# A change to a kernel

A Trainium2 kernel in Tile. Each change is traced through the code before it is run; then its result is given, and at the end why.

## The inputs

From the reference program:

~~~python
D_MODEL = 1024
BATCH = 1
SEQ = 2048
DEPTH = 1
N_MIXERS = 2
MLSTM_HEADS = 4
MLSTM_DK = 128
MLSTM_DV = D_MODEL // MLSTM_HEADS
MLSTM_CHUNK = 128
QK_WIDTH = MLSTM_HEADS * MLSTM_DK
V_WIDTH = MLSTM_HEADS * MLSTM_DV
N_GATE_COLS = 4 * MLSTM_HEADS
MLSTM_IN_WIDTH = 2 * QK_WIDTH + 2 * V_WIDTH + N_GATE_COLS
FORGET_BIAS = 3.0
POOL_WINDOWS = (2, 4, 8, 16)
POOL_GROUPS = len(POOL_WINDOWS)
POOL_GROUP_WIDTH = D_MODEL // POOL_GROUPS
D_FF = 4 * D_MODEL
PLE_DIM = 256
N_MLSTM_LAYERS = (DEPTH + N_MIXERS - 1) // N_MIXERS
N_POOL_LAYERS = DEPTH // N_MIXERS
EPS = 1e-6
kernel_name = 'hybrid_mlstm_pool_encoder'
_drawn_inputs = setup_inputs
def setup_inputs(seed: int = 0) -> dict:
    key = jax.random.key(seed)
    ks = jax.random.split(key, 24)
    def nrm(k, shape, fan_in):
        return jax.random.normal(k, shape, jnp.float32) * (fan_in ** -0.5)
    def gain(k, shape):
        return 1.0 + 0.05 * jax.random.normal(k, shape, jnp.float32)
    nA, nB = N_MLSTM_LAYERS, N_POOL_LAYERS
    gate_base = jnp.array([0.0, FORGET_BIAS, 0.0, FORGET_BIAS], jnp.float32)[None, :, None]
    return {
        'x': jax.random.normal(ks[0], (BATCH, SEQ, D_MODEL), jnp.float32),
        'p': jax.random.normal(ks[1], (DEPTH, BATCH, SEQ, PLE_DIM), jnp.float32),
        'norm_mix': gain(ks[2], (DEPTH, D_MODEL)),
        'norm_mlp': gain(ks[3], (DEPTH, D_MODEL)),
        'norm_ple': gain(ks[4], (DEPTH, D_MODEL)),
        'norm_final': gain(ks[5], (D_MODEL,)),
        'mlstm_w_in': nrm(ks[6], (nA, D_MODEL, MLSTM_IN_WIDTH), D_MODEL),
        'mlstm_b_gates': gate_base + 0.1 * jax.random.normal(ks[7], (nA, 4, MLSTM_HEADS), jnp.float32),
        'mlstm_head_norm': gain(ks[8], (nA, V_WIDTH)),
        'mlstm_w_out': nrm(ks[9], (nA, V_WIDTH, D_MODEL), V_WIDTH),
        'pool_w_in': nrm(ks[10], (nB, D_MODEL, D_MODEL), D_MODEL),
        'pool_w_grp': nrm(ks[11], (nB, POOL_GROUPS, POOL_GROUP_WIDTH, POOL_GROUP_WIDTH), POOL_GROUP_WIDTH),
        'pool_scale': gain(ks[12], (nB, D_MODEL)),
        'pool_w_out': nrm(ks[13], (nB, D_MODEL, D_MODEL), D_MODEL),
        'mlp_w1': nrm(ks[14], (DEPTH, D_MODEL, D_FF), D_MODEL),
        'mlp_w2': nrm(ks[15], (DEPTH, D_FF, D_MODEL), D_FF),
        'ple_w': nrm(ks[16], (DEPTH, PLE_DIM, D_MODEL), PLE_DIM),
        'ple_gate_w': nrm(ks[17], (DEPTH, D_MODEL, D_MODEL), D_MODEL),
        'ple_gate_b': 0.02 * jax.random.normal(ks[18], (DEPTH, D_MODEL), jnp.float32),
    }
def setup_inputs(seed=0):
    import zlib
    import numpy as np
    out = dict(_drawn_inputs(seed))
    spreads = {}
    factors = {'norm_ple': 23.113, 'ple_gate_b': 57.812}
    for name, (base, spread) in spreads.items():
        noise = np.random.default_rng([zlib.crc32(name.encode()), seed]).standard_normal(out[name].shape)
        drawn = base * np.exp(spread * noise) if base else spread * noise
        out[name] = __import__('jax').numpy.asarray(drawn.astype(out[name].dtype))
    for name, factor in factors.items():
        out[name] = (out[name] * factor).astype(out[name].dtype)
    return out
~~~

## The kernel

This version passes the check below. Parts that the changes do not touch are left out, as marked.

~~~python
from contextlib import ExitStack
import concourse.bass as bass
import concourse.tile as tile
from concourse import mybir
from concourse.masks import make_identity
from concourse._compat import with_exitstack
F32 = mybir.dt.float32
F32R = mybir.dt.float32r
AF = mybir.ActivationFunctionType
ALU = mybir.AluOpType
AX = mybir.AxisListType
PSUM = bass.MemoryType.PSUM
DRAM = bass.MemoryType.DRAM
P = 128
S = 2048
D = 1024
KD = D // P
NC = S // P
H = 4
# ... lines 20 to 49 left out
):
    nc = tc.nc
    x, p, out = x[0], p[0, 0], out[0]
    w_in, w_out, w1, w2, ple_w, gate_w = (w[0] for w in (w_in, w_out, w1, w2, ple_w, gate_w))
    const = ctx.enter_context(tc.tile_pool(name="const", bufs=1))
    dram = ctx.enter_context(tc.tile_pool(name="dram", bufs=1, space=DRAM))
    psm = ctx.enter_context(tc.tile_pool(name="psm", bufs=1, space=PSUM))
    sb = ctx.enter_context(tc.tile_pool(name="sb", bufs=1))
    def ps_mm(name):
        return psm.tile([P, 512], F32, tag="mm", bufs=4, name=name)
    def ps_tr(name):
        return psm.tile([P, 512], F32, tag="tr", bufs=3, name=name)
    def ps_s(name):
        return psm.tile([P, 512], F32, tag="s", bufs=1, name=name)
    def Ht(name, shape, dt=F32):
        return sb.tile(shape, dt, tag="H", bufs=NH, name=name)
    def Ot(name, shape, dt=F32):
        return sb.tile(shape, dt, tag="O", bufs=NO, name=name)
    def Xt(name, shape, dt=F32):
        return sb.tile(shape, dt, tag="X", bufs=3, name=name)
    def Ut(name, shape, dt=F32):
        return sb.tile(shape, dt, tag="U", bufs=2, name=name)
    def St(name, shape, dt=F32):
        return sb.tile(shape, dt, tag="S", bufs=6, name=name)
# ... lines 74 to 132 left out
    def split(hi, lo, src, eng=None):
        A.copy(hi, src)
        return behind(lambda: (eng or V).tensor_tensor(lo, src, hi.bitcast(F32), op=ALU.subtract))
# ... lines 136 to 143 left out
    behind.on = False
# ... lines 145 to 163 left out
    def small(nm, bufs=3):
        return sb.tile([P, 8], F32, tag=nm, bufs=bufs, name=nm)
# ... lines 166 to 169 left out
    class Weight:
# ... lines 171 to 173 left out
        def dma(self, tile_=None):
            self.st = (tile_ or Ht)("wst", self.shape)
            at = 0
            for src in self.srcs:
                n = src.shape[-1]
                SP.dma_start(self.st[..., at:at + n], src)
                at += n
        def prep(self, eng=None, gain=None):
            self.hi = Ht("whi", self.shape, F32R)
            self.lo = Ht("wlo", self.shape, F32R)
            if gain is None:
                split(self.hi, self.lo, self.st, eng)
            else:
                A.activation(self.hi, self.st, AF.Copy, scale=gain)
                V.scalar_tensor_tensor(self.lo, self.st, gain, self.hi.bitcast(F32), op0=ALU.mult, op1=ALU.subtract)
            self.st = None
    def cols_w(w, c0, n=P):
        return Weight(w[:, c0:c0 + n].rearrange("(k p) n -> p k n", p=P), [P, KD, n])
    def rows_w(w, r0):
        return Weight(w[r0:r0 + P, :], [P, D])
    class Job:
        def __init__(self, groups, weights=(), side=()):
            self.groups, self.weights, self.side = groups, list(weights), list(side)
            self.ready = False
            self.at = [[] for _ in self.groups]
    def run(jobs):
        def dma(i):
            if i < len(jobs):
                for w in jobs[i].weights:
                    w.dma()
        for i, j in enumerate(jobs):
            if i == 0 and j.ready:
                dma(1)
            elif i == 0:
                dma(0)
                for w in j.weights:
                    w.prep()
                dma(1)
            dma(i + 2)
            nxt = [w.prep for w in jobs[i + 1].weights] if i + 1 < len(jobs) else []
            if any(j.at):
                for i, g in enumerate(j.groups):
                    for f in j.at[i] + (nxt if i == 0 else []) + [g]:
                        f()
            else:
                weave(j.groups, nxt + j.side)
    class Prep:
# ... lines 221 to 226 left out
        def dma(self):
            if self.raw is None:
                self.raw = []
                for j in range(4):
                    t = Ot("raw", [P, D])
                    SP.dma_start(t, self.load(j))
                    self.raw.append(t)
        def square(self, j):
            if j == 0:
                self.ss, self.xs = small("ss"), []
            xs = Ht("xs", [P, D])
# ... lines 238 to 247 left out
        def tr(self, k):
# ... lines 249 to 256 left out
        def dma1(self, j):
            self.raw = self.raw or []
            t = Ot("raw", [P, D])
            SP.dma_start(t, self.load(j))
            self.raw.append(t)
        def norm1(self, j):
            ss = small("ss1")
            xs = Ht("xs", [P, D])
            A.activation(xs, self.raw[j], AF.Square, scale=1.0 / 32.0, accum_out=ss[:, 0:1])
            r = rstd(ss[:, :1], 1)
            for g, sl in rowc["mix"]:
                V.scalar_tensor_tensor(xs[:, sl], self.raw[j][:, sl], r[:, 0:1], g, op0=ALU.mult, op1=ALU.mult)
            self.xs1 = xs
        def tr1(self, j):
# ... lines 271 to 283 left out
            sl = slice(j * P, (j + 1) * P)
            for i in range(2):
                for g4 in range(2):
                    hi, lo = self.pair[g4 * 2 + i]
                    A.copy(hi[:, :, sl], pts[g4][:, i * 256:(i + 1) * 256].rearrange("p (k t) -> p k t", t=P))
                for g4 in range(2):
                    hi, lo = self.pair[g4 * 2 + i]
                    V.tensor_tensor(lo[:, :, sl], pts[g4][:, i * 256:(i + 1) * 256].rearrange("p (k t) -> p k t", t=P),
                                    hi[:, :, sl].bitcast(F32), op=ALU.subtract)
        def steps(self):
            return [self.dma, self.norm] + [lambda k=k: self.tr(k) for k in range(KD)]
# ... lines 295 to 310 left out
    class Early(Prep):
# ... lines 312 to 317 left out
        def norm(self):
            ss = small("sse4")
            junk = Ht("junk", [P, D])
# ... lines 321 to 329 left out
        def get(self, m):
            self.z[m] = shuffled(self.d, m, Ot)
        def tr(self, k):
# ... lines 333 to 342 left out
        def trs(self):
            return [lambda k=k: self.tr(k) for k in range(KD)]
# ... lines 345 to 348 left out
    NF = DFF // P
    NQ = S // 256
    SEVEN = [("A11", "B11", 0), ("A12", "B21", 2), ("S2", "T2", 0), ("S1", "T1", 1), ("S3", "T3", 0),
             ("S4", "B22", 1), ("A22", "T4", 0)]
    sub_, add_ = ALU.subtract, ALU.add
    def products(A_, B_, n, after):
# ... lines 355 to 366 left out
        return [product(i, *s) for i, s in enumerate(SEVEN)]
    def inner(A_, B_, n, after):
# ... lines 369 to 380 left out
        return [product(i, *s) for i, s in enumerate(SEVEN)]
# ... lines 382 to 389 left out
    class Left:
        def __init__(self, n):
            self.n, self.ops = n, {}
        def preps(self, eng, eng2=None):
# ... lines 394 to 400 left out
            def s12():
                alloc()
                (r1, r2), s = self.r, self.s[0]
                eng.tensor_tensor(s[:, 0], r1[:, :, P:], r2[:, :, P:], op=add_)
                eng.tensor_tensor(s[:, 1], s[:, 0], r1[:, :, :P], op=sub_)
            def s34():
                (r1, r2), s = self.r, self.s
                eng2.tensor_tensor(s[1][:, 0], r1[:, :, :P], r1[:, :, P:], op=sub_)
                eng2.tensor_tensor(s[1][:, 1], r2[:, :, :P], s[0][:, 1], op=sub_)
            def op(names, src, cut):
                def f():
                    t = src()
                    hl = hi_lo(t.shape)
                    split(hl[0], hl[1], t)
                    for i, nm in enumerate(names):
# ... lines 416 to 425 left out
    class LeftW(Left):
        def __init__(self, w, c0):
            super().__init__(4)
            self.w, self.c0 = w, c0
        def dma(self):
            self.r = []
            for j in range(2):
                t = Ot("wst", [P, 4, 256])
                SP.dma_start(t, self.w[j * 512:j * 512 + 512, self.c0:self.c0 + 256].rearrange("(k p) n -> p k n", p=P))
                self.r.append(t)
    class Right1:
        def __init__(self):
            self.z, self.ops, self.due = {}, {}, {}
        def split(self, nm):
            for m in range(2):
                self.split1(nm, m)
        def split1(self, nm, m):
            hl = hi_lo([P, 2, 512])
            self.due[nm, m] = split(hl[0], hl[1], self.z[nm, m])
# ... lines 445 to 455 left out
    class Inner(Right1):
# ... lines 457 to 463 left out
        def split(self, nm, tile_=Ht):
            t = tile_("op", [P, 2, 2, 256], F32R)
            self.due[nm] = split(t[:, 0], t[:, 1], self.y[nm])
            self.ops[nm] = t
# ... lines 468 to 471 left out
    class Job7:
        def __init__(self, left, B_, n, after, prep=None):
            self.left, self.groups = left, products(left, B_, n, after)
            self.prep = left.preps(V) if prep is None else prep
            self.side, self.post = [], [[] for _ in self.groups]
    def run7(jobs, deep=None, ahead=0):
        def dma(i):
            if i < len(jobs):
                jobs[i].left.dma()
        for i, j in enumerate(jobs):
# ... lines 482 to 487 left out
            nxt = jobs[i + 1].prep if i + 1 < len(jobs) else []
# ... lines 489 to 494 left out
            weave([both(g, p_) for g, p_ in zip(j.groups, j.post)], nxt + j.side)
    gt = {}
    def feat_group(w, pr, evac, c0, bank=ps_mm):
        def f():
# ... lines 499 to 501 left out
            evac(pr.order(ps), c0)
# ... lines 503 to 508 left out
    def k_shuffle(t, h, c0):
        for m in range(2):
            if h == 0:
                kty[c0, m] = Ht("y", [P, 8, H, 32])
            y = kty[c0, m]
            V.transpose(y[:, :, h, :], t[:, 2 * m:2 * m + 2].rearrange("p c (b i) -> p (c b) i", i=32))
            if h == H - 1:
                for a in range(4):
                    (G if c0 >= 8 else SP).dma_start(kt_d[(c0 + 2 * m) * P:(c0 + 2 * m + 2) * P, a].rearrange("(b i) e -> i b e", i=32),
                                y[32 * a:32 * a + 32].rearrange("i b h j -> i b (h j)"))
                del kty[c0, m]
    def kq_evac(qk, h):
        def f(ps, c0):
# ... lines 522 to 527 left out
            store(c0, kq_d[c0:c0 + 4, :, qk, h, :].rearrange("c p t -> p c t"), t)
            if qk == 0:
                k_shuffle(t, h, c0)
        return f
    def o_evac(j):
        def f(ps, c0):
# ... lines 534 to 536 left out
            store(c0, og_d[c0:c0 + 4, :, j, :].rearrange("c p t -> p c t"), t)
        return f
    def slab_job(prs, blk, col, evac, banks=(ps_mm, ps_mm)):
        w = cols_w(w_in, col)
        return Job([feat_group(w, prs[s], evac, blk * 8 + s * 4, banks[s]) for s in range(2)], [w])
# ... lines 542 to 544 left out
    def v_evac(dst, blk, h, ps):
# ... lines 546 to 559 left out
        else:
            for i, x_ in enumerate((hi, lo)):
                store(blk * 8, dst[..., i, h:h + n, :], x_.bitcast(F32))
    def v_groups(prs, blk, c0, n, ws, nk):
        gate = c0 + n == D
        def group(tt):
            first = blk == 1 and c0 == 0 and tt == 0
            pr, sl = prs[tt // 4], slice((tt % 4) * P, (tt % 4 + 1) * P)
            ps1 = []
            def high():
                ps = ps_mm("psv")[:, :n]
                ps1.append(ps)
                for k in range(KD):
                    for xk in (pr.hi, pr.lo):
                        TE.matmul(ps, xk[k][:, sl], ws[k // nk].hi[:, k % nk], start=k == 0 and xk is pr.hi, stop=False)
            def f():
                ps = ps1[0] if first else ps_mm("psv")[:, :n + 16 * gate]
                if first:
                    for k in range(KD):
                        TE.matmul(ps, pr.hi[k][:, sl], ws[k // nk].lo[:, k % nk], start=False, stop=k == KD - 1)
                else:
                    for k in range(KD):
                        w = ws[k // nk]
                        mm3(ps, pr.hi[k][:, sl], pr.lo[k][:, sl], w.hi[:, k % nk], w.lo[:, k % nk],
                            k == 0, k == KD - 1)
                v_evac(pr.rows(v_d, blk * 8 + tt), blk, c0 // DV, ps[:, :n])
# ... lines 586 to 591 left out
    def w_rows(k0, k1, c0, n):
        return w_in[k0 * P:k1 * P, c0:c0 + n].rearrange("(k p) n -> p k n", p=P)
    def v_jobs(prs, blk):
        wa = [Weight(w_rows(k, k + 2, VC, 512), [P, 2, 512]) for k in range(0, KD, 2)]
        wb = [Weight(w_rows(k, k + 4, VC + 512, 256), [P, 4, 256]) for k in range(0, KD, 4)]
        wc = [Weight([w_rows(k, min(k + 3, KD), c0, n) for c0, n in ((VC + 768, 256), (GC, 16))],
                     [P, min(3, KD - k), 272]) for k in range(0, KD, 3)]
        b, c = v_groups(prs, blk, 512, 256, wb, 4), v_groups(prs, blk, 768, 256, wc, 3)
        return Job(v_groups(prs, blk, 0, 512, wa, 2), wa), Job(c + b, wc + wb)
# ... lines 601 to 635 left out
        I, F = z(4), z(5)
# ... lines 637 to 655 left out
        V.tensor_tensor(g, I, b, op=ALU.subtract)
# ... lines 657 to 736 left out
    def bwd_steps(c):
        s = {}
        def load():
            s["kt"] = kt_load(c, Ot)
# ... lines 741 to 743 left out
        def two():
            cbw["C"] = state_update(cbw.get("C"), s["wk"], s["vx"], 1, c)
            r = [Ht(nm, [P, H, DVX], F32R) for nm in ("Chi", "Clo")]
            split(r[0], r[1], cbw["C"])
# ... lines 748 to 751 left out
    class TokensA(Right1):
# ... lines 753 to 760 left out
        def make(self, m):
            s = {}
            def new(nm):
                s[nm] = Ot("z", [P, 2, 512])
            def store(nm):
                G.dma_start(ta_d[int(nm[1]) - 1, m], s[nm])
            def t1():
                new("T1")
                for i in range(2):
                    t, (h2, l2), (h1, l1) = s["T1"][:, i], self.parts("B12", 2 * m + i), self.parts("B11", 2 * m + i)
# ... lines 771 to 774 left out
                store("T1")
            def less(nm, a, b):
                def f():
                    new(nm)
                    for i in range(2):
                        t = s[nm][:, i]
                        if a[0] == "T":
                            for n_, x_ in enumerate(self.parts(b, 2 * m + i)):
                                V.tensor_tensor(t, s[a][:, i] if n_ == 0 else t, x_.bitcast(F32), op=sub_)
# ... lines 784 to 789 left out
            return [t1, less("T2", "B22", "T1"), less("T3", "T2", "B11"), less("T4", "B21", "T2")]
        def zload(self, nm):
            for m in range(2):
                self.z[nm, m] = Ot("z", [P, 2, 512])
# ... lines 794 to 816 left out
    def kq_pair(B_, blk, qk, hp):
        yy = {}
        def finish(t, i, l):
            h, c0 = 2 * hp + i, blk * 8 + 4 * l
            t = t.rearrange("p (c t) -> p c t", c=4)
            SP.dma_start(kq_d[c0:c0 + 4, :, qk, h, :].rearrange("c p t -> p c t"), t)
# ... lines 823 to 830 left out
            if yy[l][1] == 2:
                for m in range(2):
                    for a in range(4):
                        G.dma_start(kt_d[(c0 + 2 * m) * P:(c0 + 2 * m + 2) * P, a, 64 * hp:64 * hp + 64].rearrange("(b i) e -> i b e", i=32),
                                    y[32 * a:32 * a + 32, m].rearrange("i b h j -> i b (h j)"))
        return pair_job(B_, blk, (QC if qk else KC) + hp * 256, finish, None if qk else DK ** -0.5)
    def o_pair(B_, blk, jp):
        def finish(t, i, l):
            j, c0 = 2 * jp + i, blk * 8 + 4 * l
            act(t, t, AF.Sigmoid)
            V.tensor_scalar_mul(t, t, gains["hn"][:, j:j + 1])
            SP.dma_start(og_d[c0:c0 + 4, :, j, :].rearrange("c p t -> p c t"), t.rearrange("p (c t) -> p c t", c=4))
        return pair_job(B_, blk, OC + jp * 256, finish)
    wo = [rows_w(w_out, k * P) for k in range(KD)]
    class Chunk:
        Cf = Cs = None
        ss, nss = None, H
        def __init__(self, c):
# ... lines 849 to 859 stand in the diff
            self.vx = v_load(c)
            self.kt = kt_load(c)
            self.cb = None
            if c < NC - 1:
                self.cb = [Ht(nm, [P, H, DVX], F32R) for nm in ("Chi", "Clo")]
                for i in range(2):
                    G.dma_start(self.cb[i], cb_d[c, :, i].bitcast(F32R))
        def dma2(self):
            c = self.c
            self.og = Ot("og", [P, KD, P])
            SP.dma_start(self.og, og_d[c])
            self.xt = Ot("xt", [P, D])
            SP.dma_start(self.xt, x[c * P:(c + 1) * P, :])
        def scores(self):
            self.pS = ps_s("pS")
            for h in range(H):
                TE.matmul(self.pS[:, h * P:(h + 1) * P], self.kq[:, 0, h], self.kq[:, 1, h], start=True, stop=True)
        def pre(self):
            for d in range(2):
                G.tensor_tensor(self.ib[:, d], self.kq[:, 1], self.ib[:, d], op=ALU.mult)
        def exp(self, j):
            d, h = divmod(j, H)
            i = d * 64 + h * NC + self.c
            act(self.mb[:, d, h], self.mb[:, d, h], AF.Exp, bias=gcol[:, i:i + 1])
            if h == H - 1:
                sgn = 1 if d == 0 else -1
                G.affine_select(out=self.mb[:, d], in_=self.mb[:, d], pattern=[[0, H], [sgn, P]],
                                compare_op=ALU.is_ge, fill=0.0, base=0, channel_multiplier=-sgn)
        def weights(self):
            for d in range(2):
                V.tensor_tensor(self.mb[:, d], self.pS.rearrange("p (h t) -> p h t", h=H), self.mb[:, d], op=ALU.mult)
        def weights2(self):
            self.pT = [Ht("pTh", [P, 2, H, P], F32R), Ht("pTl", [P, 2, H, P], F32R)]
            for d in range(2):
                A.copy(self.pT[0][:, d], self.mb[:, d])
            for d in range(2):
                V.tensor_tensor(self.pT[1][:, d], self.mb[:, d], self.pT[0][:, d].bitcast(F32), op=ALU.subtract)
            self.nt = [None, None]
        def q_split(self):
            self.qs = [Ht("qsh", [P, 2, H, P], F32R), Ht("qsl", [P, 2, H, P], F32R)]
            split(self.qs[0], self.qs[1], self.ib, G)
# ... lines 901 to 928 left out
        def norm(self):
# ... lines 930 to 934 left out
            fs = [[lambda h=h, a=a: A.activation(a, a, AF.Copy, scale=rd[:, h:h + 1]),
                   lambda h=h, a=a, b=b: V.scalar_tensor_tensor(a, b, rd[:, H + h:H + h + 1], a, op0=ALU.mult, op1=ALU.add),
                   lambda h=h, a=a: A.activation(jk[:, h], a, AF.Square, scale=1.0 / 16.0, accum_out=ss[:, h:h + 1])]
                  for h, (a, b) in enumerate(zip(fwd, bwd))]
# ... lines 939 to 954 left out
        def tr_split(self, g4):
# ... lines 956 to 959 left out
            split(self.hi[:, ks], self.lo[:, ks], self.og[:, ks], V)
# ... lines 961 to 967 left out
        def out_mm(self, n):
            ps = self.po[n] = ps_mm("pso")
            sl = slice(n * 512, (n + 1) * 512)
            for k in range(KD):
                mm3(ps, self.hi[:, k], self.lo[:, k], wo[k].hi[:, sl], wo[k].lo[:, sl], k == 0, k == KD - 1)
        def out_add(self, n):
            sl = slice(n * 512, (n + 1) * 512)
            V.tensor_tensor(self.xt[:, sl], self.po.pop(n), self.xt[:, sl], op=ALU.add)
# ... lines 976 to 980 left out
    class Left2(Left):
        def __init__(self, q, p0, n):
            super().__init__(n)
            self.q, self.p0 = q, p0
        def dma(self):
            n, p0 = self.n, self.p0
            if n > 2:
                self.r = []
                for c in range(2):
                    t = Ht("hst", [P, n, 256])
                    SP.dma_start(t, hid_d[self.q, :, c, p0:p0 + n])
                    self.r.append(t)
            else:
                t = Ht("hst", [P, 2, n, 256])
                self.r = [t[:, 0], t[:, 1]]
                SP.dma_start(t, hid_d[self.q, :, :, p0:p0 + n])
    class Right2:
        def __init__(self, p):
            self.p, self.ops = p, {}
        def dma(self, tile_=Ht):
            self.r = []
            for j in range(2):
                t = tile_("wst", [P, 2, 512])
                SP.dma_start(t, w2[(2 * self.p + j) * P:(2 * self.p + j + 1) * P, :].rearrange("p (l n) -> p l n", l=2))
                self.r.append(t)
        def preps(self):
            def t12():
                self.t = [Ht("ta", [P, 2, 512])]
                (r1, r2), t = self.r, self.t
                V.tensor_tensor(t[0][:, 0], r1[:, 1], r1[:, 0], op=sub_)
                V.tensor_tensor(t[0][:, 1], r2[:, 1], t[0][:, 0], op=sub_)
            def t34():
                self.t.append(Ht("ta", [P, 2, 512]))
                (r1, r2), t = self.r, self.t
                V.tensor_tensor(t[1][:, 0], r2[:, 1], r1[:, 1], op=sub_)
                V.tensor_tensor(t[1][:, 1], r2[:, 0], t[0][:, 1], op=sub_)
            def op(names, src):
                def f():
                    t = src()
                    hl = hi_lo(t.shape)
                    split(hl[0], hl[1], t)
                    for i, nm in enumerate(names):
                        self.ops[nm] = tuple(x[:, i] if len(names) > 1 else x for x in hl)
                return f
            return [t12, op(["B11"], lambda: self.r[0][:, 0]), t34, op(["B21", "B22"], lambda: self.r[1]),
                    op(["T1", "T2"], lambda: self.t[0]), op(["T3", "T4"], lambda: self.t[1])]
# ... lines 1027 to 1031 left out
    class Tokens0(Right1):
# ... lines 1033 to 1036 left out
        def steps(self, t):
            s = {}
            def load():
                s["raw"] = Ot("raw", [P, D])
                SP.dma_start(s["raw"], h1_d[t])
            def square(chunk):
                chunk.ss, chunk.nss = small("ssh"), H + 1
                A.activation(Ht("xs", [P, D]), s["raw"], AF.Square, scale=1.0 / 32.0, accum_out=chunk.ss[:, H:H + 1])
            def norm(chunk):
                s["xs"] = Ht("xs", [P, D])
                V.scalar_tensor_tensor(s["xs"], s["raw"], chunk.rh[:, H:H + 1], rowc["mlp"], op0=ALU.mult, op1=ALU.mult)
            def tr():
                z = Ot("zt", [P, KD, P])
# ... lines 1050 to 1055 left out
                sl = slice((t % 4) * P, (t % 4 + 1) * P)
                SP.dma_start(x0_d[t // 4, :, :, sl].rearrange("k p t -> p k t"), z)
            return [load, square, norm, tr]
# ... lines 1059 to 1065 left out
        def sums(self, nm):
            z = self.z
            for m in range(2):
                if nm in ("T3", "T2"):
                    z[nm, m] = Ht("z", [P, 2, 512])
                    V.tensor_tensor(z[nm, m], z["B22", m], z["B12" if nm == "T3" else "T1", m], op=sub_)
                elif nm == "T1":
                    z["T1", m] = z["B12", m]
                    V.tensor_tensor(z["T1", m], z["T1", m], z["B11", m], op=sub_)
# ... lines 1075 to 1077 left out
    class Early_row(Early):
        def dma(self):
            self.raw = []
            for j in range(4):
                t = (Ot if j < 3 else Ht)("raw", [P, D])
                SP.dma_start(t, self.load(j))
                self.raw.append(t)
# ... lines 1085 to 1088 left out
        def sq(self, j):
            if j == 0:
                self.ss, self.junk = small("sse4"), Ht("junk", [P, D])
# ... lines 1092 to 1096 left out
    class Tokens1(Right1):
# ... lines 1098 to 1102 left out
        def at(self, nm, m, tile_=Ht):
            return shuffled(self.e[int(nm[2]) - 1].d, 2 * (int(nm[1]) - 1) + m, tile_)
        def sums(self, m):
            s = {}
            def load():
                for nm in ("B12", "B22", "B11", "B21"):
                    s[nm] = self.at(nm, m, Ht if nm == "B21" else Ot)
# ... lines 1110 to 1118 left out
        def zload(self, nm):
            for m, tile_ in enumerate((Ot, Ht)):
# ... lines 1121 to 1125 left out
    class Left1(LeftW):
# ... lines 1127 to 1132 left out
        def steps(self):
# ... lines 1134 to 1136 left out
            def op(names, src, cut):
                def f():
                    t = src()
                    hl = hi_lo(t.shape)
                    e = split(hl[0], hl[1], t)
                    for i, nm in enumerate(names):
# ... lines 1143 to 1145 left out
            def s12():
                self.s = [Ht("sa", [P, 2, n, P])]
                (r1, r2), s_ = self.r, self.s[0]
                V.tensor_tensor(s_[:, 0], r1[:, :, P:], r2[:, :, P:], op=add_)
                V.tensor_tensor(s_[:, 1], s_[:, 0], r1[:, :, :P], op=sub_)
            def s34():
                self.s.append(Ht("sa", [P, 2, n, P]))
                (r1, r2), s_ = self.r, self.s
                V.tensor_tensor(s_[1][:, 0], r1[:, :, :P], r1[:, :, P:], op=sub_)
# ... lines 1155 to 1159 left out
    class Left2nd:
        def __init__(self, a, b):
            self.a, self.b, self.ops, self.due = a, b, {}, {}
        def steps(self):
            s = {}
            def sums():
                x1, x2 = (x_.r[1][:, :, :P] for x_ in (self.a, self.b))
# ... lines 1167 to 1171 left out
            def op(names, src):
                def f():
                    x = src()
                    t = Ht("op", [P, 2] + list(x.shape[1:]), F32R)
                    e = split(t[:, 0], t[:, 1], x)
                    for i, nm in enumerate(names):
# ... lines 1178 to 1180 left out
            def op2(names, i0):
                def f():
                    t = Ht("op", [P, 2, 2, 2, P], F32R)
                    e = split(t[:, 0], t[:, 1], s["t"][:, i0:i0 + 2])
                    for i, nm in enumerate(names):
# ... lines 1186 to 1195 left out
    class UpPair:
# ... lines 1197 to 1201 left out
        def __init__(self, blk, B_, p_):
            self.blk, self.B_, self.p = blk, B_, p_
            self.e0 = Ut
            self.left = [Left1(2 * p_ + i) for i in range(2)]
# ... lines 1206 to 1208 left out
            for x_, l in zip("fg", self.left):
                self.units |= {nm + x_: f for nm, f in l.steps().items()}
            self.units |= self.second.steps()
            for i, x_ in enumerate("fg"):
                g = products(self.left[i], B_, 4, lambda n, ps, i=i: self.late.append(lambda: self.after(i, n, ps)))
                self.units |= {f"{x_}{n}": g[n] for n in OUT}
                self.units |= {f"D{x_}": self.left[i].dma, f"Q{x_}": lambda i=i: self.last(i)}
            self.units |= {f"m{n}": g for n, g in enumerate(inner(self.second, B_.inner, 2, lambda n, ps: self.late.append(lambda: self.after2(n, ps))))}
        def put(self, x_, t, i, l):
            q = self.blk * 4 + l * 2
            SP.dma_start(hid_d[q:q + 2, :, i, 2 * self.p + x_].rearrange("q p t -> p q t"), t.rearrange("p (q t) -> p q t", q=2))
# ... lines 1220 to 1222 left out
        def after(self, x_, n, ps):
            e = self.e[x_]
            if n in (0, 2, 3):
                e[n] = (self.e0 if n == 0 else St)("e", [P, 512])
                A.copy(e[n], ps)
            elif n == 6:
# ... lines 1229 to 1231 left out
                self.put(x_, t, 1, 0)
            else:
# ... lines 1234 to 1236 left out
                self.put(x_, t, *{4: (1, 1), 5: (0, 1)}[n])
        def after2(self, n, ps):
            x_, h = {0: (0, 0), 1: (0, 0), 2: (0, 1), 3: (1, 1), 4: (1, 1), 5: (0, 1), 6: (1, 0)}[n]
            t = self.e[x_][0][:, h * 256:(h + 1) * 256]
            V.tensor_tensor(t, ps, t, op=add_)
        def last(self, x_):
            t = self.e[x_].pop(0)
            self.sq(t)
            self.put(x_, t, 0, 0)
    def down_job(q, pairs, rows):
# ... lines 1247 to 1249 left out
        def after(i, ps):
            if i == 0:
                o.extend(Ot("o", [P, 2, 512]) for _ in range(2))
# ... lines 1253 to 1255 left out
            elif i == 6:
# ... lines 1257 to 1270 left out
    class Early_p:
        def __init__(self, t0):
            self.t0 = t0
            self.d = dram.tile([8, 32, 4, P], F32, name=f"p{t0}_d")
        def dma(self):
            self.raw = Ht("praw", [P, 4, PLE])
            if self.t0 >= NC // 2:
                SP.dma_start(self.raw, p[self.t0 * P:(self.t0 + 4) * P, :].rearrange("(j t) n -> t j n", t=P))
            else:
                for j in range(4):
                    SP.dma_start(self.raw[:, j], by_quad(p.rearrange("(c t) n -> c t n", t=P), self.t0 + j))
        def put(self):
            shuffle(self.d, 0, [self.raw[:, j] for j in range(4)], Ot)
# ... lines 1284 to 1286 left out
        def split(self):
            self.hi, self.lo = Ht("pTh", [P, 2, 512], F32R), Ht("pTl", [P, 2, 512], F32R)
            split(self.hi, self.lo, self.z)
    class Early_h:
        def __init__(self, t0):
            self.d = dram.tile([32, 32, 4, 64], F32, name=f"h2{t0}_d")
# ... lines 1293 to 1305 left out
    class Tok:
        def __init__(self, t, pt, e):
            self.t, self.pt, self.e = t, pt, e
        def load(self):
            self.h2 = (Ht if self.t < 2 else Ot)("h2", [P, D])
            SP.dma_start(self.h2, ple_rows(h1_d, self.t))
        def norm(self):
            ss, self.r = small("ss1"), small("rt", 4)[:, 0:1]
            A.activation(Ht("jn", [P, D]), self.h2, AF.Square, scale=1.0 / 32.0, accum_out=ss[:, 0:1])
            rstd(ss[:, :1], 1, self.r)
        def tr(self, i):
            if i == 0:
                self.hi, self.lo = Ht("xTh", [P, KD, P], F32R), Ht("xTl", [P, KD, P], F32R)
            if self.e:
                ks = slice(4 * i, 4 * i + 4)
                hi, lo = (x_[:, ks].rearrange("p k (q t) -> p k q t", q=4) for x_ in (self.hi, self.lo))
                split(hi, lo, self.e.z[i][:, self.t % 2])
# ... lines 1323 to 1326 left out
            split(self.hi[:, ks], self.lo[:, ks], pt.rearrange("p (k t) -> p k t", t=P))
        tr0, tr1 = (lambda self: self.tr(0)), (lambda self: self.tr(1))
        def gate(self, n):
            sl = slice(n * 512, (n + 1) * 512)
            self.pg = pg = ps_mm("pg")
            for k in range(KD):
                mm3(pg, self.hi[:, k], self.lo[:, k], wgt[k].hi[:, sl], wgt[k].lo[:, sl], k == 0, k == KD - 1)
        def half(self, n, gate=True):
# ... lines 1335 to 1338 left out
            sl, pg = slice(n * 512, (n + 1) * 512), self.pg
            tk = slice((self.t % 4) * P, (self.t % 4 + 1) * P)
            pl = ps_tr("pl")
            for k in range(2):
                mm3(pl, self.pt.hi[:, k, tk], self.pt.lo[:, k, tk], wpl[k].hi[:, sl], wpl[k].lo[:, sl], k == 0, k == 1)
            g, h = St("g", [P, 512]), self.h2[:, sl]
            V.scalar_tensor_tensor(g, pg, self.r, rowc["gb"][:, sl], op0=ALU.mult, op1=ALU.add)
# ... lines 1346 to 1349 left out
        def fin(self):
# ... lines 1351 to 1353 left out
            for n in range(parts):
                sl = slice(n * D // parts, (n + 1) * D // parts)
                V.scalar_tensor_tensor(self.h2[:, sl], self.h2[:, sl], r[:, 0:1], rowc["nf"][:, sl], op0=ALU.mult, op1=ALU.mult)
                if self.t < NC - 2:
                    G.dma_start(ple_rows(out_t, self.t)[..., sl], self.h2[:, sl])
                else:
                    for i in range(4):
                        (SP if i < 2 else A).dma_start(ple_rows(out_t, self.t)[i, :, sl], self.h2[32 * i:32 * i + 32, sl])
    def x_tile(t):
        return x[t * P:(t + 1) * P, :]
    pa = {1: [Prep(lambda j, s=s: x_tile(8 + s * 4 + j), gains["mix"]) for s in range(2)],
          0: [Early(lambda j, s=s: x_tile(s * 4 + j), gains["mix"], f"mix{s}_d") for s in range(2)]}
    jobs = {}
    seq = []
    for b in (1, 0):
        jobs[b, "v"] = v_jobs(pa[b], b)
        if b == 1:
            continue
        jobs[b, "k"] = [slab_job(pa[b], b, KC + h * P, kq_evac(0, h)) for h in range(H)]
# ... lines 1373 to 1379 stand in the diff
        (kq_pair, [(0, 0), (0, 1)]), (kq_pair, [(1, 0), (1, 1)]), (o_pair, [(0,), (1,), (2,), (3,)]))]
    pairs1 = kp + qp + op_
    seq = [jobs[0, "v"][1], jobs[0, "v"][0], fin]
    strict(V, A, TE)
    v0 = jobs[1, "v"][0]
    v0.ready = True
    p0 = pa[1][0]
    p0.dma1(0)
    row1 = Xt("row1", [P, D])[0:1]
    SP.dma_start(row1, norm_mix[0].unsqueeze(0))
    halves = [slice(n * 512, (n + 1) * 512) for n in range(2)]
    rowc["mix"] = []
    for sl in halves:
        pb_ = ps_mm("prow")
        TE.matmul(pb_, ones[0:1], row1[:, sl], start=True, stop=True)
        rowc["mix"].append((pb_, sl))
    v0.weights[0].dma()
    p0.dma1(1)
    for w in v0.weights[1:]:
        w.dma()
    p0.dma1(2)
    p0.dma1(3)
    p0.norm1(0)
    row = Ht("row_mix", [P, D])
    for pb_, sl in rowc["mix"]:
        A.copy(row[:, sl], pb_)
    rowc["mix"] = [(row, slice(0, D))]
    v0.weights[0].prep()
    p0.tr1(0)
    v0.weights[1].prep()
    v0.weights[2].prep()
    p0.norm1(1)
    v0.weights[3].prep()
    v0g = list(v0.groups)
    v0g[0]()
    p0.tr1(1)
    pa[1][1].dma()
    v0g[1]()
    p0.norm1(2)
# ... lines 1419 to 1424 left out
    p0.tr1(2)
    p0.norm1(3)
# ... lines 1427 to 1429 left out
    p0.tr1(3)
    p1.scale()
    strict()
    v0.groups = [lambda: weave(v0g[4:5], pa[1][1].steps()[2:])] + v0g[5:]
# ... lines 1434 to 1441 left out
    vj = jobs[1, "v"][1]
    mk = [xa.make(m) for m in range(2)]
    vj.side += [f for i in range(4) for f in (mk[0][i], mk[1][i])]
    vj.side += [f1.left.dma, lambda: xa.zload("T2"), lambda: xa.zload("T1")] + f1.prep[:3] + [lambda: xa.split("T2")] + f1.prep[3:] + [
        lambda: xa.split("T1")]
    f1.post[0] += [lambda: xa.zload("T3"), lambda: xa.zload("T4")]
    f1.post[1] += [lambda: xa.split("T3")]
    f1.post[2] += [lambda: xa.split("T4")]
    w0 = jobs[0, "v"][1].weights
    pairs1[-2].side += pa[0][0].gets()
    pairs1[-2].side += [lambda w=w: w.dma(Ot) for w in w0[:3]]
    t0, t1 = pa[0][0].trs(), pa[0][1].gets()
    for i, fs in enumerate(([w0[0].prep, w0[1].prep] + t0[:2], t0[2:6], t0[6:] + [w0[2].prep, lambda: w0[3].dma(Ot)], t1[:2] + [lambda: w0[4].dma(Ot)],
                            t1[2:], [w0[3].prep], [w0[4].prep])):
        f2.post[i] += fs
    u1, u0 = jobs[0, "v"]
    u0.groups = [lambda: weave(u0g[:4], pa[0][1].trs())] + (u0g := list(u0.groups))[4:9] + [
        lambda: gate_rows(0)] + u0g[9:10] + [gate_next] + u0g[10:12] + [gate_next] + u0g[12:14] + [gate_next] + u0g[14:16] + [gate_next]
    bw = []
# ... lines 1461 to 1476 stand in the diff
    LOADS = [s - 2 for s in STEPS]
    run_ = []
    for i, (g, pre) in enumerate(all_):
        fs = [bw[n][0] for n, s_ in enumerate(LOADS) if s_ == i]
        fs += {1: [lambda: gate_col("w", wcol)], 2: [lambda: gate_col("g", gcol)], 3: [lambda: gate_col("em", ecol)]}.get(i, [])
        if i == len(first) - 1:
            fs += [lambda: slabs[0].weights[0].prep(), lambda: slabs[1].weights[0].dma()]
        if i == len(first) - 2:
            fs += [lambda: slabs[0].weights[0].dma()]
        fs += pre
        fs += [bw[n][1] for n, s_ in enumerate(STEPS) if s_ == i]
        fs += [g]
        fs += [bw[n][2] for n, s_ in enumerate(STEPS) if s_ == i]
        run_ += fs
    u1.groups = run_
    u1.ready = True
    ch = [Chunk(c) for c in range(NC)]
    def step(c, nm):
        z, nx, n2 = (ch[i] if i < NC else None for i in (c, c + 1, c + 2))
        f = {"d2": z.dma2, "s": z.state, "sc": z.state_hi, "sl": z.state_lo, "r0": lambda: z.dens(0), "r1": lambda: z.dens(1),
             "m": z.norm, "me": z.norm_end}
        f |= {f"n{d}{h}": lambda d=d, h=h: z.num(d, h) for d in range(2) for h in range(H)}
        if c > 0:
            l = ch[c - 1]
            f |= {f"o{n}{k}": lambda n=n, g=g: g(n) for n in range(2) for k, g in (("m", l.out_mm), ("a", l.out_add))}
            f |= {f"{k}{i}": lambda i=i, g=g: g(i) for i in range(2) for k, g in (("T", l.transpose), ("t", l.tr_split))}
        if c > 1:
            f["o'"] = lambda: ch[c - 2].out_add(1)
        if nx:
            f |= {"d1": nx.dma1, "S": nx.scores, "k": nx.wk_split, "w": nx.weights, "w2": nx.weights2, "q": nx.q_split, "p1": nx.pre}
            f |= {f"e{j}": lambda j=j: nx.exp(j) for j in range(8)}
        if n2:
# ... lines 1509 to 1522 stand in the diff
    jobs[0, "v"][1].ready = True
    strict(V, A, TE)
    run(seq)
    x0, x1 = Tokens0(), Tokens1()
    up = [[UpPair(b, (x0, x1)[b], p_) for p_ in range(NF // 4)] for b in range(2)]
    def row_load(nm, src):
        rowc[nm] = Ht(f"row_{nm}", [P, D])
        SP.dma_start(rowc[nm], src.partition_broadcast(P))
    XC = 4
    tp = {c: x0.steps(c - XC) for c in range(XC, XC + 8)}
# ... lines 1533 to 1539 stand in the diff
        for nm in TURN if c > 1 else TURN_1:
            if nm == "xl":
                if c in tp:
                    tp[c][0]()
            elif nm == "xq":
                if c - 1 in tp:
                    tp[c - 1][1](ch[c])
            elif nm == "xn":
                if c - 1 in tp:
                    tp[c - 1][2](ch[c])
# ... lines 1550 to 1556 stand in the diff
            if c == NC - 2 and nm in ("d", "o0m", "o1m"):
                x0.zload({"d": "B12", "o0m": "B22", "o1m": "B11"}[nm])
    TAIL = "n00 n01 n02 n03 o' d2 W Z2 T0 T1 r0 t0 t1 U3 n10 n11 n12 n13 r1 m P1 o0m o0a X1 me o1m T15 o1a".split()
    l, l1 = ch[NC - 1], ch[NC - 2]
    u0 = up[0][0].units
    extra = {"T15": l.transposes, "W": lambda: [u0[nm]() for nm in ("Df", "Dg")],
             "P1": lambda: [u0[nm]() for nm in ("a11f", "s12f")], "X1": lambda: x0.split("B11"), "U3": lambda: x0.sums("T3")}
    extra |= {"Z2": lambda: x0.zload("B21")}
    for nm in TAIL:
        extra[nm]() if nm in extra else step(NC - 1, nm)()
    HEAD = "s34f f0 o34f f3 a11g f2 a22f f5 s12g f4 o12g g0 is ia f6 Df' "
    UP = (HEAD + "i12 g3 s34g m0 m1 o34g g2 i34 m2 m3 i22 a22g g5 Dg' a11f' m4 s12f' g4 m5 m6 o12f' Qf Qg g6").split()
    UP00 = ("f0 O0 U1 XT1 o12f O1 U2 XT2 s34f o34f f3 XB22 f2 XT3 f5 a11g s12g f4 O0a o12g U4 g0 O1a a22f XT4 g3 is ia s34g Df' "
            "g2 o34g f6 i12 a22g g5 Dg' i22 a11f' s12f' g4 o12f' ! i34").split()
    UP0 = (HEAD + "i12 g3 s34g g2 o34g a22g g5 Dg' i22 a11f' s12f' g4 o12f' ! i34").split()
    UP1 = ("s34f f0 .g6 o34f f3 a11g .m0 .m1 f2 a22f .m2 .m3 f5 s12g .m4 f4 o12g .m5 .m6 g0 .Qf .Qg is ia f6 Df' "
           "i12 g3 s34g m0 m1 o34g g2 i34 m2 m3 i22 a22g g5 Dg' a11f' m4 s12f' g4 m5 m6 o12f' Qf Qg g6").split()
    UP7 = ("a11g f0 s12g g0 o12g f3 s34f g3 o34f f2 s34g g2 o34g f5 is ia g5 i12 m0 m1 a22f f4 i34 m2 m3 i22 a22g g4 "
           "m4 f6 m5 m6 Qf Qg g6").split()
    u0 |= {f"O{n}{k}": lambda n=n, f=f: f(n) for n in range(2) for k, f in (("", l.out_mm), ("a", l.out_add))}
    u0 |= {f"U{i}": lambda i=i: x0.sums(f"T{i}") for i in (1, 2, 4)} | {f"X{nm}": lambda nm=nm: x0.split(nm) for nm in ("T1", "T2", "B22", "T3", "T4")}
    side = {}
    def before(b, p_, nm, *fs):
        side.setdefault((b, p_, nm), []).extend(fs)
    def inners(b, x_, z, sums, *nms):
        fs = [lambda nm=nm, t=t: x_.inner.split(nm, t) for nm, t in zip(
            ("b11", "b21", "b22", "t2", "t1", "t3", "t4"), [Xt] * 3 + [Ht] * 4)]
        before(b, 0, sums, lambda: x_.inner.sums(z()))
        for i, (p_, nm) in enumerate(nms):
            before(b, p_, nm, fs[i])
        up[b][1].e0 = St
    inners(0, x0, lambda: [x0.z["B21", m] for m in range(2)], "!",
           (1, "f0"), (1, ".g6"), (1, ".g6"), (1, "f3"), (1, "f3"), (1, "f2"), (1, "f2"))
    e0, e1 = x1.e
    before(0, 1, "g2", lambda: row_load("mlp", norm_mlp[0]), e0.dma)
    def spread(*at):
        for p_, nm, *fs in at:
            before(0, p_, nm, *fs)
    J = lambda f, *a: lambda: f(*a)
    spread((1, "m4", J(e0.sq, 0)), (1, "m5", J(e0.sq, 1)), (2, "f0", J(e0.sq, 2)), (2, "f3", J(e0.sq, 3)), (2, "f2", e0.rstd, J(e0.mul, 0)),
           (2, "f5", J(e0.mul, 1)), (2, "g3", J(e0.mul, 2)), (2, "g5", J(e0.mul, 3)),
           (3, "f0", J(e0.put, 0)), (3, "f3", J(e0.put, 1)), (3, "f2", J(e0.put, 2)), (3, "g3", J(e0.put, 3)), (3, "g5", e1.dma),
           (4, "f0", J(e1.sq, 0)), (4, "f3", J(e1.sq, 1)), (4, "f2", J(e1.sq, 2)), (4, "f5", J(e1.sq, 3)), (4, "f4", e1.rstd),
           (4, "g0", J(e1.mul, 0)), (4, "f6", J(e1.mul, 1)), (4, "g3", J(e1.mul, 2)), (4, "g5", J(e1.mul, 3)),
           (5, "f0", J(e1.put, 0)), (5, "f3", J(e1.put, 1)), (5, "f2", J(e1.put, 2)), (5, "g0", J(e1.put, 3)))
# ... lines 1602 to 1607 left out
    before(0, 7, "f4", Z("T1"))
    before(0, 7, "f6", X("B11", 0), Z("T2"))
    before(0, 7, "g3", X("B11", 1))
    before(0, 7, "m0", X("T1", 0))
    before(0, 7, "g2", X("T1", 1), Z("B22"))
# ... lines 1613 to 1621 left out
    ENTER = [0, 0, 4, 8, 10, 13, 16, 19, 21, 24, 27, 29, 32, 35, 40, 40]
# ... lines 1623 to 1626 left out
    for i in range(2, NF // 2):
        e0, e1 = ENTER[i - 1], ENTER[i]
        if i >= NF // 2 - 2:
            e0, e1 = (35, 38) if i == NF // 2 - 2 else (38, 40)
        down[max(e0 - 1, 0)].side.append(pairs[i].dma)
        steps = pairs[i].preps()
        for j, f in enumerate(steps):
            down[e0 + j * (e1 - e0) // len(steps)].side.append(f)
    steps = [pr.preps() for pr in pairs[:2]]
    d0 = down[0].prep
    before(1, 6, "g5", lambda: pairs[0].dma(Ot))
    before(1, 7, "g0", lambda: pairs[1].dma(Ot))
    for nm, fs in (("f3", [steps[0][0]]), ("g3", [steps[0][1]]), ("f2", [steps[0][4], down[0].left.dma]), ("g2", [steps[0][3]]),
                   ("f5", [steps[0][2]]), ("g5", [steps[0][5]]), ("m0", [steps[1][0]]), ("f4", [steps[1][1], steps[1][4]]),
                   ("m2", [steps[1][3]]), ("g4", [d0[0], d0[1], down[1].left.dma]), ("m4", [d0[2]]), ("f6", [d0[3]]),
                   ("g6", [steps[1][2], d0[4]])):
# ... lines 1643 to 1645 left out
    behind.on = True
    for b in range(2):
        for p_ in range(NF // 4):
            cur = up[b][p_].units
            nx = up[b][p_ + 1].units if p_ + 1 < NF // 4 else up[1][0].units if b == 0 else {}
            order = UP7 if b and p_ == NF // 4 - 1 else UP00 if b == p_ == 0 else (UP0, UP1, UP)[min(p_, 2)]
            for nm in order:
                for f in side.get((b, p_, nm), []):
# ... lines 1654 to 1656 left out
                old, x_ = list(due), nm.lstrip(".")
                if x_[0] in "Qm" or x_[0] in "fgO" and x_[-1].isdigit():
# ... lines 1659 to 1661 left out
                elif nm[0] == ".":
                    up[b][p_ - 1].units[x_]()
                elif nm.endswith("'"):
# ... lines 1665 to 1670 left out
    behind.on = False
# ... lines 1672 to 1677 left out
    gp = [lambda k=k: wgt[k].prep(None, gains["ple"][:, k:k + 1]) for k in range(KD)]
# ... lines 1679 to 1681 left out
    late = {41: [wgt[0].dma, wgt[1].dma],
# ... lines 1683 to 1686 left out
            46: [gp[6], gp[7], toks[0].tr0, pp[0].split],
# ... lines 1688 to 1692 left out
    for t in range(NC):
# ... lines 1694 to 1696 left out
        if t == 0:
# ... lines 1698 to 1702 left out
            wpl[0].prep()
            wpl[1].prep()
# ... lines 1705 to 1711 left out
        if i == 2 and t + 2 < NC:
            pp[g].split()
# ... lines 1714 to 1730 left out
def kernel(**inputs):
# ... lines 1732 to 1740 left out
    o = nc.dram_tensor("out_0", (1, S, D), F32, kind="ExternalOutput").ap()
# ... lines 1742 to 1745 left out
~~~

## The check

Each version is built for the chip and then run in the instruction-level simulator with its race detector on. The run must end, and the outputs must be finite and agree with the reference within bounds. A version can fail by a data race, a semaphore race, a deadlock, NaN or inf, wrong values, a read of memory that it has not written, or a refusal by the build. The simulator fills memory that was never written with NaN and refuses most reads of bytes that still belong to an earlier tile. Tile gives a tile its slot at its first write; tiles of one tag take their slots in the order in which the code first writes them, while other ready work may be reordered; a deadlock over slots is found when the kernel is built.

## Change 1, to the kernel above

~~~diff
--- before.py
+++ after.py
@@ -849,11 +849,12 @@
             self.c, self.po = c, {}
         def dma(self):
             c = self.c
-            self.kq = Ht("kq", [P, 2, H, P])
+            new = Ht if c else Xt
+            self.kq = new("kq", [P, 2, H, P])
             SP.dma_start(self.kq, kq_d[c])
-            self.mb = Ht("mb", [P, 2, H, P])
+            self.mb = new("mb", [P, 2, H, P])
             SP.dma_start(self.mb, nm_d[c].partition_broadcast(P))
-            self.ib = Ht("ib", [P, 2, H, P])
+            self.ib = new("ib", [P, 2, H, P])
             SP.dma_start(self.ib, in_d[c].partition_broadcast(P))
         def dma1(self):
             c = self.c
@@ -1373,7 +1374,6 @@
         jobs[b, "q"] = [slab_job(pa[b], b, QC + h * P, kq_evac(1, h), (ps_mm, (ps_tr, ps_mm)[b])) for h in range(H)]
         jobs[b, "o"] = [slab_job(pa[b], b, OC + j * P, o_evac(j)) for j in range(KD)]
     o, q = jobs[0, "o"], jobs[0, "q"]
-    qb = Job([j.groups[1] for j in q])
     fin = Job([], [])
     xa = TokensA(pa[1])
     kp, qp, op_ = [[f(xa, 1, *x_) for x_ in xs_] for f, xs_ in (
@@ -1461,16 +1461,16 @@
     for c in range(NC - 1, 0, -1):
         bw.append(bwd_steps(c))
     o, q = jobs[0, "o"], jobs[0, "q"]
-    slabs = jobs[0, "k"] + o[:6] + q + o[6:]
+    slabs = jobs[0, "k"] + q + o
     back = {}
     def prep_ahead(i):
         for n, f in ((2, "dma"), (1, "prep")):
             if i + n < len(slabs):
-                getattr(slabs[i + n].weights[0], f)()
+                getattr(slabs[i + n].weights[0], f)(*[Ot] * (f == "dma" and i > 9))
     u1g = list(u1.groups)
     first = [(g, []) for g in u1g]
     work = [(j.groups[n], [lambda i=i: prep_ahead(i)] if n == 0 else [])
-            for i, j in enumerate(slabs[:14]) for n in range(2 if i < 10 else 1)]
+            for i, j in enumerate(slabs[:12]) for n in range(2)]
     all_ = first + work
     STEPS = [4, 5, 7, 9, 11, 12, 14, 15, 18, 19, 21, 22, 24, 25, 27]
     assert len(STEPS) == len(bw)
@@ -1509,14 +1509,15 @@
             f |= {"d": n2.dma, "p": n2.pre}
         return f.get(nm, lambda: None)
     TR = (
-        "D1 a0 D P7 o6a c0 a1 o6b o7a p0 a2 E0 S0 o7b b0 c1 d_ k0 w0 w20 a3 q0 b1 c2 p_ a4 n00 n01 n02 n03 c3 e0 e1 e2 e3 e4 e5 e6 e7 S s sc d1 d2 sl k w w2 a5 "
-        "n10 n11 n12 n13 b2 q r0 r1 m d c4 a6 me b3 c5 p a7").split()
+        "D1 D w4 E0 k0 a0 o4a a1 S0 p0 w0 o4b w20 q0 w5 a2 o5a n00 n01 n02 n03 s sc n10 n11 n12 n13 sl d_ d1 c0 o5b r0 r1 m c1 a3 w6 p_ o6a "
+        "e0 e1 e2 e3 e4 e5 e6 e7 me c2 a4 S k o7a w w2 q c3 a5 o6b c4 a6 a7 d2 d p o7b").split()
     z = ch[0]
-    tr = {"P7": lambda: slabs[15].weights[0].prep(), "o6a": o[6].groups[0], "o6b": o[6].groups[1], "o7a": o[7].groups[0], "o7b": o[7].groups[1], "D": z.dma, "D1": z.dma1, "p0": z.pre,
+    tr = {"D": z.dma, "D1": z.dma1, "p0": z.pre,
           "E0": lambda: [z.exp(j) for j in range(8)], "S0": z.scores, "k0": z.wk_split, "w0": z.weights, "w20": z.weights2, "q0": z.q_split,
           "d_": ch[1].dma, "p_": ch[1].pre}
-    tr |= {f"b{i}": g for i, g in enumerate(qb.groups)}
-    tr |= {f"a{i}": w.dma for i, w in enumerate(wo)} | {f"c{i}": w.prep for i, w in enumerate(wo)}
+    tr |= {f"o{i}{x_}": o[i].groups[n] for i in range(4, 8) for n, x_ in enumerate("ab")}
+    tr |= {f"w{i}": lambda i=i: prep_ahead(8 + i) for i in range(4, 8)}
+    tr |= {f"a{i}": lambda w=w: w.dma(Ot) for i, w in enumerate(wo)} | {f"c{i}": w.prep for i, w in enumerate(wo)}
     fin.groups = [tr[nm] if nm in tr else step(0, nm) for nm in TR]
     run([v0, vj])
     run7(pairs1)
@@ -1533,7 +1534,7 @@
     tp[XC][0] = lambda f=tp[XC][0]: (row_load("mlp", norm_mlp[0]), f())
     TURN = ("n00 e0 n01 e1 n02 e2 n03 d1 e3 o' s e4 e5 e6 e7 sc xq T0 T1 S w r0 t0 t1 p1 q n10 n11 n12 n13 xt r1 k w2 sl xl m d2 d "
             "o0m o0a o1m me xn").split()
-    TURN_1 = ("n00 e0 n01 e1 n02 e2 n03 d1 e3 s e4 e5 e6 e7 sc T0 T1 S w r0 t0 t1 q c6 n10 n11 n12 n13 r1 k w2 c7 sl m d2 d "
+    TURN_1 = ("n00 e0 n01 e1 n02 e2 n03 d1 e3 s e4 e5 e6 e7 sc T0 T1 S w r0 t0 t1 c5 q c6 n10 n11 n12 n13 r1 k w2 c7 sl m d2 d "
               "o0m o0a o1m me").split()
     strict(V, A, TE)
     for c in range(1, NC - 1):
@@ -1550,7 +1551,7 @@
             elif nm == "xt":
                 if c - 2 in tp:
                     tp[c - 2][3]()
-            elif nm in ("c6", "c7"):
+            elif nm in ("c5", "c6", "c7"):
                 wo[int(nm[1])].prep()
             else:
                 step(c, nm)()
~~~

### Trace

1. The diff, hunk by hunk.
 - `Chunk.dma`: chunk 0's `kq`, `mb`, `ib` take tag X (bufs=3) in place of H; other chunks keep H.
 - `qb` is deleted.
 - `slabs` becomes k, q, o (4+4+8). Stages loaded by `prep_ahead(i)` with i > 9 go to tag O. `work` is 12 slabs with two groups each.
 - `TR` and `tr`: `P7`, `b0..b3` and the old o6/o7 places go; `o4a..o7b` and `w4..w7` come; `wo` stages go to O; `c5` leaves.
 - `TURN_1` and its dispatcher gain `c5`.

2. Length of the group list. Before: i = 0..9 gave two groups and i = 10..13 one, so 24. Now 12 × 2 = 24. `first` is unchanged, so `all_` keeps its length and `STEPS` still addresses the same positions. The first 8 work groups are still k. With eight v groups in `first`, the k slabs fill 8..15. `bw[8]` is chunk 7, the first one whose kt comes from block 0. It has STEP 18 and loads at 16, after head 3's second group at 15, which writes `kt_d` for chunks 4..7. That closes.

3. Weight chain by hand. The start preps slab 0 and loads slab 1. `prep_ahead(0)`: dma 2, prep 1. `prep_ahead(5)`: dma 7, prep 6. `prep_ahead(9)`: dma 11 (H), prep 10. `prep_ahead(10)`: dma 12 with Ot, prep 11. `prep_ahead(11)`: dma 13 with Ot, prep 12. In TR, `w4` is `prep_ahead(12)`: dma 14, prep 13. `w5`: dma 15, prep 14. `w6`: i+2 = 16 fails `if i + n < len(slabs)`, prep 15. `w7` is never named in TR. Slabs 12..15 are o[4..7]. `o4a` follows prep 12, `o5a` follows `w4`, `o6a` follows `w5`, `o7a` follows `w6`. None is prepped twice or used before prep.

4. Call form: `f(*[Ot] * (f == "dma" and i > 9))`. A list times a bool gives one or no argument. `dma(self, tile_=None)` accepts Ot; `prep` gets none, since `f == "dma"` is false. Shape [P, KD, 128] is 4096 bytes per partition, as is a `wo` stage [P, 1024], and O already holds `raw` [P, D]. In `tr`, `lambda w=w: w.dma(Ot)` binds each weight. That closes.

5. Are `kq_d` rows complete before chunk loads? `D` reads `kq_d[0]`, `d_` reads row 1, `d` reads row 2. All k and q groups now sit in `work`, before `fin`, so rows 0..7 are written in code order first. Removing `b0..b3` loses no store: q.groups[1] is reached by `for n in range(2)`. The printed use of `qb` was only in the removed line.

6. Is `og_d` complete before `d2`? o[0..3] run in `work`. TR has `o4a`, `o5a`, `o6a`, `o7a` all before `d2`, each storing chunks 0..3 for its j. `d2` of chunk 0 reads row 0, with all eight j written. `o4b..o7b` store chunks 4..7. `o7b` is last in TR, and the first reader of row 4 comes at c = 4. The DRAM dependency is between `og_d` accesses that Tile tracks.

7. Chunk 0 order: `D1 D w4 E0 k0 ... S0 p0 w0 ... w20 q0`. `exp` and `scores` precede `weights`; `weights` precedes `weights2`; `pre` precedes `q_split`; `dma1` precedes `wk_split`. Then `n00..n03 s sc n10..n13 sl`, `r0 r1 m`, `me`. State follows k0.

8. Chunk 1 order: `d_` then `d1`, `p_`, `e0..e7`, `S k o7a w w2 q`. Every use follows its load. `d` loads chunk 2 and `p` pres it; TURN_1 has no `p1`, so chunk 2 is pre'd once. At c = 1 `d` loads chunk 3, and TURN's `p1` pres it at c = 2. No double multiplication of `ib`.

9. A new order: `me` now comes before `d2`. In the old TR, TURN, TURN_1 and TAIL, `d2` came first. Does `norm_end` need `self.og` or `self.xt`? Its lines are left out. The printed users of those are `tr_split` (`self.og[:, ks]`) and `out_add` (`self.xt`), both run in later turns. The printed `norm` works with `fwd`, `bwd`, `rd`, `ss`, and `chunk.rh` is ready for `xn` after `me`. Nothing printed makes `norm_end` touch `og`.

10. X slots. Chunk 0 makes exactly three tiles of 2·4·128·4 = 4096 bytes, the size of `row1`, so tag X does not grow through these. `row1` was last read by the early `prow` matmuls. Last uses: `kq` in `S0`/`p0`, `mb` in `w20`, `ib` in `q0`; all precede the next printed Xt, the `inner.split` at UP, so the three are released. Whether an omitted line holds an X tile across `D` cannot be seen.

11. O slots in TR. Slab 13 is staged at entry; `w4` loads 14 and frees 13. With `a0`, `a1`: 14, a0, a1. `w5` briefly makes 14, 15, a0, a1 and frees 14. `a2`: four. `c0`: three; `c1 a3`: 15, a2, a3; `w6`: two; `c2 a4 c3 a5 c4 a6 a7`: a5, a6, a7. `d2` adds `og` and `xt`: five. `c5 c6 c7` at c = 1 free three before chunk 1's `d2`. At the start `p0` and `pa[1][1]` stage eight `raw` tiles in O, but `p0.norm1(0)` and `p0.norm1(1)` finish with the first two before `pa[1][1].dma()`, so up to six are live, and NO appears roomy enough. SP being an in-order queue does no harm, since each wait is for a prep already earlier in code.

12. H slots, the deadlock candidate. Both halves of the block 0 activations now live longer: the first until `o7a`, the second until `o7b`. Their tag is in omitted lines; taking H as the worst, that is 8 more slots than the old order between its early `o7a` and the new one. Against it, the old TR kept the q slabs' `whi`/`wlo` alive for `b0..b3` (8 slots at first, 4 still at `w2`), held raw `wo` stages in H, and had prepped `c3` by `w2`. A rough count at new `k`: 16 activations, 3 chunk tiles, about 6 of vx/wk/cb, 2 state, 6 `wo`, 4 slabs, 2 outputs, so 39. Old at `w2`: 8 activations, 8 prepped and about 2 raw `wo`, 4 q weights, about 9 for chunk 0, about 9 for chunk 1, 2 state, near 42 or above. The new peak is not shown to be higher.

13. PSUM. `pS` has one slot. `S0` is released by `w0` with only `p0` between; `S` is released by `w` with `k` and `o7a` between, and `o7a` uses ps_mm by the default banks. The q second groups use ps_tr, one bank each, evacuated in the group. Each is its own tile in its own bank, and the Trainium skill's rule that engines must stay apart by bank and quadrant is served by the same per-tile dependencies.

14. `c5`. `wo[5]` is loaded by `a5` in TR and prepped in TURN_1 before `q`; its first reader is `out_mm` at `o0m` of c = 1. The dispatcher tuple names `c5`, so it is not passed to `step`, where it would have been a silent no-op. `c0..c4` are in TR, `c6`, `c7` in TURN_1: eight preps, each once.

15. Weighing. No fault is found in data order. The riskiest new access is the longer-lived activations under H, closed only by comparison with the q weights that left; next is the `me` before `d2` order, closed by `og` being used in `tr_split`. Should it fail, a slot deadlock is the likeliest form. The forecast is a pass.

Verdict before the run: it passes the check (chance of passing: 79 in 100).

### Result

The version passed the check.

## Why change 1 passed

A near version deadlocked:

~~~text
DeadlockException: Deadlock detected!
Tile mb_5091 (needed by I-5092, InstDMACopy from kernel.py::855) is waiting for a slot of tag 'H' of pool 'sb' (bufs=39); all of that tag's slots are held by Chi_4954, Clo_4955, kq_5089, pTh_5073, pTl_5074, qsh_5079, qsl_5080, vh_4948, vl_4949, whi_4886, whi_4981, whi_5014, whi_5040, whi_5083, wk_5027, wlo_4887, wlo_4982, wlo_5015, wlo_5041, wlo_5084, wst_5018, wst_5038, wst_5087, xT_2482, xT_2485, xT_2506, xT_2509, xT_2512, xT_2515, xT_2532, xT_2535, xT_2640, xT_2643, xT_2679, xT_2682, xT_2717, xT_2720, xT_2755, xT_2758.
[cut]
~~~

From that version to this one (the hunks that bear on the fault; 3 others are left out):

~~~diff
--- before.py
+++ after.py
@@ -1466,5 +1467,5 @@
         for n, f in ((2, "dma"), (1, "prep")):
             if i + n < len(slabs):
-                getattr(slabs[i + n].weights[0], f)()
+                getattr(slabs[i + n].weights[0], f)(*[Ot] * (f == "dma" and i > 9))
     u1g = list(u1.groups)
     first = [(g, []) for g in u1g]
@@ -1509,6 +1510,6 @@
         return f.get(nm, lambda: None)
     TR = (
-        "D1 D a0 a1 E0 w4 o4a c0 a2 S0 p0 k0 w0 w5 o5a w20 q0 c1 a3 d_ w6 o6a c2 a4 n00 n01 n02 n03 s sc d1 w7 o7a c3 a5 p_ sl e0 e1 e2 e3 e4 e5 e6 e7 "
-        "S k o4b w w2 n10 n11 n12 n13 r0 r1 c4 a6 q o5b m c5 a7 d2 o6b me d p o7b").split()
+        "D1 D w4 E0 k0 a0 o4a a1 S0 p0 w0 o4b w20 q0 w5 a2 o5a n00 n01 n02 n03 s sc n10 n11 n12 n13 sl d_ d1 c0 o5b r0 r1 m c1 a3 w6 p_ o6a "
+        "e0 e1 e2 e3 e4 e5 e6 e7 me c2 a4 S k o7a w w2 q c3 a5 o6b c4 a6 a7 d2 d p o7b").split()
     z = ch[0]
     tr = {"D": z.dma, "D1": z.dma1, "p0": z.pre,
@@ -1517,5 +1518,5 @@
     tr |= {f"o{i}{x_}": o[i].groups[n] for i in range(4, 8) for n, x_ in enumerate("ab")}
     tr |= {f"w{i}": lambda i=i: prep_ahead(8 + i) for i in range(4, 8)}
-    tr |= {f"a{i}": w.dma for i, w in enumerate(wo)} | {f"c{i}": w.prep for i, w in enumerate(wo)}
+    tr |= {f"a{i}": lambda w=w: w.dma(Ot) for i, w in enumerate(wo)} | {f"c{i}": w.prep for i, w in enumerate(wo)}
     fin.groups = [tr[nm] if nm in tr else step(0, nm) for nm in TR]
     run([v0, vj])
~~~

In the near version the tight place is `d_`, where chunk 1's `kq`, `mb` and `ib` take tag H. The rule, from the message, from Tile's order of first writes and from `strict(V, A, TE)`, which keeps each of these engines in code order, is that a tile waiting for an H slot cannot count on a release that stands on such an engine at or behind a later first write of H by that same engine, nor on one that needs work standing there.

In the near version all 39 slots were held at that point. They were 16 `xT`, five `whi`/`wlo` pairs, three `wst`, nine chunk 0 tiles (`Chi`, `Clo`, `vh`, `vl`, `wk`, `pTh`, `pTl`, `qsh`, `qsl`) and the new `kq`. The pairs are likely slabs 12, 13 and 14 plus `wo[0]` and `wo[1]`. The `wst` tiles are likely slab 15, `wo[2]` and `wo[3]`.

The passing `TR` runs `o4b`, `n00` to `n13`, `s` and `sl` before `d_`, and `c0` after it. `w.dma(Ot)` and `(*[Ot] * (f == "dma" and i > 9))` put those stages in O. The printed holders at `d_` are then the 16 `xT` and the pairs of slabs 13 and 14, 20 slots, plus the state tiles and the two `nt` tiles, whose lines are left out.

On a chip. No chip run of this version is shown, and a pass in the simulator leaves that open.

The trace in hindsight. The forecast was right. Step 12 named the right danger but tested it at `k`, not at `d_`, and closed it by a rough comparison. "about 2 raw `wo`": at old `w2` only `a4` is staged and unprepped, so 1. "near 42 or above": tag H has `bufs=39`, no diff alters it, and the old code builds, so at most 39 slots are held at once, and a total above that in code order is no measure of the room. Its new total of 39 therefore left no shown margin. It rested on rough counts and left-out tile lines. Steps 9, 10 and 11 leaned on left-out lines for `norm_end`, X holders and O capacity. The result settles those doubts for the build and the simulator, and the message confirms 16 `xT` tiles in H.

To carry over. When units are reordered around a full tag, list the live tiles at each new first write, here chunk 1's `kq`, `mb` and `ib` at `d_`, and check that enough releasing reads stand earlier in code; do not compare with a rough peak of the old order.
